# A change to a kernel

A Trainium2 kernel in raw Bass. Each change is traced through the code before it is run; then its result is given, and at the end why.

## The inputs

From the reference program:

~~~python
D_MODEL = 1024
BATCH = 1
SEQ = 512
DEPTH = 1
D_FF = 2816
FOX_HEADS = 8
FOX_HEAD_DIM = 64
FOX_WIDTH = FOX_HEADS * FOX_HEAD_DIM
Q_BLOCK = 128
GLA_HEADS = 4
GLA_DK = 64
GLA_DV = 128
GLA_KEY_WIDTH = GLA_HEADS * GLA_DK
GLA_VAL_WIDTH = GLA_HEADS * GLA_DV
GLA_GATE_RANK = 16
GLA_TAU = 16.0
GLA_CHUNK = 64
NORM_EPS = 1e-6
IN_SPLITS = [FOX_WIDTH, FOX_WIDTH, FOX_WIDTH, FOX_HEADS,
             GLA_KEY_WIDTH, GLA_KEY_WIDTH, GLA_VAL_WIDTH, GLA_GATE_RANK, GLA_VAL_WIDTH,
             D_MODEL, D_MODEL]
D_IN = sum(IN_SPLITS)
IN_OFFSETS = [sum(IN_SPLITS[:i + 1]) for i in range(len(IN_SPLITS) - 1)]
kernel_name = "hybrid_fox_gla_gated_macaron"
_drawn_inputs = setup_inputs
def setup_inputs(seed: int = 0) -> dict:
    key = jax.random.key(seed)
    ks = jax.random.split(key, 24)
    L = DEPTH
    def w(k, shape, fan_in):
        return jax.random.normal(k, shape, jnp.float32) * fan_in ** -0.5
    def gain(k, n):
        return 1.0 + 0.05 * jax.random.normal(k, (L, n), jnp.float32)
    return {
        "x": jax.random.normal(ks[0], (BATCH, SEQ, D_MODEL), jnp.float32),
        "ffn1_pre_g": gain(ks[1], D_MODEL),
        "ffn1_w_gate": w(ks[2], (L, D_MODEL, D_FF), D_MODEL),
        "ffn1_w_up": w(ks[3], (L, D_MODEL, D_FF), D_MODEL),
        "ffn1_w_down": w(ks[4], (L, D_FF, D_MODEL), D_FF),
        "ffn1_post_g": gain(ks[5], D_MODEL),
        "mix_pre_g": gain(ks[6], D_MODEL),
        "w_in": w(ks[7], (L, D_MODEL, D_IN), D_MODEL),
        "b_forget": 0.1 * jax.random.normal(ks[8], (L, FOX_HEADS), jnp.float32),
        "w_alpha_up": w(ks[9], (L, GLA_GATE_RANK, GLA_KEY_WIDTH), GLA_GATE_RANK),
        "b_alpha": 0.1 * jax.random.normal(ks[10], (L, GLA_KEY_WIDTH), jnp.float32),
        "gla_norm_g": gain(ks[11], GLA_VAL_WIDTH),
        "w_branch_fox": w(ks[12], (L, FOX_WIDTH, D_MODEL), FOX_WIDTH),
        "w_branch_gla": w(ks[13], (L, GLA_VAL_WIDTH, D_MODEL), GLA_VAL_WIDTH),
        "w_out": w(ks[14], (L, D_MODEL, D_MODEL), D_MODEL),
        "mix_post_g": gain(ks[15], D_MODEL),
        "ffn2_pre_g": gain(ks[16], D_MODEL),
        "ffn2_w_gate": w(ks[17], (L, D_MODEL, D_FF), D_MODEL),
        "ffn2_w_up": w(ks[18], (L, D_MODEL, D_FF), D_MODEL),
        "ffn2_w_down": w(ks[19], (L, D_FF, D_MODEL), D_FF),
        "ffn2_post_g": gain(ks[20], D_MODEL),
    }
def setup_inputs(seed=0):
    import zlib
    import numpy as np
    out = dict(_drawn_inputs(seed))
    spreads = {}
    factors = {'ffn2_post_g': 3.743}
    for name, (base, spread) in spreads.items():
        noise = np.random.default_rng([zlib.crc32(name.encode()), seed]).standard_normal(out[name].shape)
        drawn = base * np.exp(spread * noise) if base else spread * noise
        out[name] = __import__('jax').numpy.asarray(drawn.astype(out[name].dtype))
    for name, factor in factors.items():
        out[name] = (out[name] * factor).astype(out[name].dtype)
    return out
~~~

## The kernel

This version passes the check below. Parts that the changes do not touch are left out, as marked.

~~~python
from contextlib import ExitStack
import concourse.bass as bass
from concourse import mybir
F32 = mybir.dt.float32
F32R = mybir.dt.float32r
ACT = mybir.ActivationFunctionType
ALU = mybir.AluOpType
AX = mybir.AxisListType
P = 128
N = 512
D = 1024
FF = 2816
KD, KF, TT = D // P, FF // P, N // P
HALF = D // 2
UNIT = 1024
SLOTS = 4
EPS = 1e-6
FOX_H, FOX_D = 8, 64
GLA_H, GLA_DK, GLA_DV, CHUNK = 4, 64, 128, 64
# ... lines 20 to 25 left out
FFN_UNITS = 2 * KF + KF
U_FFN1 = 0
U_MIX = U_FFN1 + FFN_UNITS
(U_SMALL, U_FV, U_GV, U_FILL, U_GATE, U_OUT, U_FFN2) = [
    U_MIX + x for x in (0, 4, 8, 12, 25, 49, 57)]
INPUT = U_FILL - U_MIX
FIRST = (("k", 0), ("q", 0), ("k", 1))
FILLERS = (("q", 1), ("gq", 0), ("gq", 1), ("gk", 0), ("gk", 1), ("k", 2), ("q", 2), ("k", 3), ("q", 3),
# ... lines 34 to 40 stand in the diff
T_GR = (0, 1, 2, 3)
QS, KH, KL = (0, 1), (2, 4), (3, 5)
def slot(u):
    return u % SLOTS
def arrivals(u):
    return 16 * (u // SLOTS + 1)
A_FFN1, A_OUT, A_FFN2 = 0, KF, KF + KD
TILES = 2
PAIRS = 2
def macaron_layer(nc, h_store, x_t, g1cols, x, w1g, w1u, w1d, g1post, gmpre, w_in, b_forget, w_alpha, b_alpha,
                  gla_g, w_bf, w_bg, w_out, gmpost, g2pre, w2g, w2u, w2d, g2post, out):
    with ExitStack() as ctx:
        def sb(name, shape, dt=F32):
            return ctx.enter_context(nc.sbuf_tensor(name, shape, dt))
        def sem(name):
            return ctx.enter_context(nc.semaphore(name))
# ... lines 57 to 64 stand in the diff
        sb("h_rest", [P, D])
        u_hi = sb("u_hi", [P, KD, N], F32R)
        u_lo = sb("u_lo", [P, KD, N], F32R)
# ... lines 68 to 74 stand in the diff
        xt = arena[:, KF - KD:KF, :]
        scr = sb("scr", [P, 7 * 1024])
        silu = scr[:, 0:1024].rearrange("p (b n) -> p b n", b=2)
        scaled = scr[:, 1024:2048]
        junk = scr[:, 2048:3072]
        normed = scr[:, 3072:5120].rearrange("p (b n) -> p b n", b=2)
        rstd_all = scr[:, 3072:3584]
# ... lines 82 to 87 stand in the diff
        ga = scr[:, 3328:4352].rearrange("p (j n) -> p j n", j=2)
        gb = scr[:, 4352:5376].rearrange("p (j n) -> p j n", j=2)
        small = scr[:, 5376:5888]
        gr_tanh = small
        half_sum = scr[0:FOX_D, 5888:6400]
        pair_sum = scr[:, 6400:6912]
        fsum = scr[:, 0:N]
        w_al = scr[:, N:N + 2 * P]
# ... lines 96 to 98 left out
        part = scr[:, 2048:4096].rearrange("p (b n) -> p b n", b=4)
# ... lines 100 to 126 left out
        bank = ctx.enter_context(nc.psum_tensor("bank", [P, 8, HALF], F32))
# ... lines 128 to 137 left out
        hi_ready, lo_ready, unit_used = sem("hi_ready"), sem("lo_ready"), sem("unit_used")
        a_hi_ready, a_lo_ready = sem("a_hi_ready"), sem("a_lo_ready")
        silu_ready, hidden_ready = sem("silu_ready"), sem("hidden_ready")
# ... lines 141 to 143 left out
        normed_ready, uT_ready, uT_hi, uT_lo = sem("normed_ready"), sem("uT_ready"), sem("uT_hi"), sem("uT_lo")
# ... lines 145 to 148 left out
        gq_out, gk_out, h_kept, h_back = sem("gq_out"), sem("gk_out"), sem("h_kept"), sem("h_back")
# ... lines 150 to 166 left out
        og_raw, og_hi_ready = sem("og_raw"), sem("og_hi_ready")
        og_lo_ready, merged = sem("og_lo_ready"), sem("merged")
        gate_sig, gate_mul = sem("gate_sig"), sem("gate_mul")
# ... lines 170 to 175 stand in the diff
        for j in range(2):
            gla_steps += [("attn", 2 * j), ("attn", 2 * j + 1), ("kv", 2 * j), ("kv", 2 * j + 1),
                          ("o", 2 * j), ("ms", 2 * j), ("o", 2 * j + 1), ("ms", 2 * j + 1)]
        cum = scr[:, 2048:2560]
        def heads_of(p, tile):
            return qk[:, p % 2, tile, :]
        def pt_block(part, s):
            hh, qb = steps[s]
            first, step = (qb + 1, TT + 1) if hh % 2 == 0 else ((TT + 1) * (TT - 1 - qb), TT + 2)
            return pt[:, part, first:first + step * qb + 1:step, :]
        def pt_row(part, hh, kb):
            first = (TT + 1) * kb + kb + 1 if hh % 2 == 0 else (TT + 1) * (TT - 1 - kb)
# ... lines 188 to 220 left out
        def gbank(g):
            return bank[:, B_GLA[g % 2 if g >= 2 else 0], :]
        plain = {}
# ... lines 224 to 229 stand in the diff
        @block.sync
        def _(sp):
            def free(u, i=0):
                sp.wait_ge(lo_ready, i + (u - SLOTS + 1))
            def load(u, src, dst=None, i=0):
                free(u, i)
                dst = raw[:, slot(u), :] if dst is None else dst
                sp.dma_start(dst, src).then_inc(raw_in[slot(u)], 16)
            def tiles(u):
                return raw[:, slot(u), :].rearrange("p (k c) -> p k c", k=KD)
# ... lines 240 to 242 left out
            def ffn_loads(u0, wg, wu, wd, peel):
                with sp.Fori(peel // 4, KF // 2) as i:
                    for j in range(4):
                        w = (wg, wu)[j % 2]
                        load(u0 + j, kmajor(w, bass.ds(i * 2 * P + (j // 2) * P, P)), tiles(u0 + j), i * 4)
                with sp.Fori(0, KF // 4) as i:
                    for j in range(4):
                        load(u0 + 2 * KF + j, wd[bass.ds(i * 4 * P + j * P, P), :], None, i * 4)
                for k in range(KF // 4 * 4, KF):
                    load(u0 + 2 * KF + k, wd[k * P:(k + 1) * P, :])
# ... lines 253 to 255 left out
            first = kmajor(w1g, slice(0, P))
# ... lines 257 to 272 left out
            for u in range(U_MIX + 1, U_GATE):
# ... lines 274 to 281 left out
                else:
                    first, col = (U_FV, C_FV) if u < U_GV else (U_GV, C_GV)
# ... lines 284 to 286 left out
            with sp.Fori(0, KD // 4) as i:
                for m in range(4):
# ... lines 289 to 294 left out
                    sp.dma_start(tiles(u + 2)[:, 0:4, :], kmajor(w_bf, bass.ds(col, P))).then_inc(raw_in[slot(u + 2)], 16)
                    sp.dma_start(tiles(u + 2)[:, 4:8, :], kmajor(w_bg, bass.ds(col, P))).then_inc(second_in[m % 2], 16)
            sp.wait_ge(h_kept, 16)
            sp.wait_ge(pv_done, FOX_H)
            sp.dma_start(h[:, :, :], h_store).then_inc(h_back, 16)
            for k in range(KD):
                if k == 2:
                    free(U_OUT + k)
                    for c, arrived in ((0, raw_in[slot(U_OUT + k)]), (HALF, second_in[0])):
                        sp.dma_start(raw[:, slot(U_OUT + k), c:c + HALF],
# ... lines 305 to 311 stand in the diff
            for c in range(2):
                cols = slice(c * HALF, (c + 1) * HALF)
                sp.wait_ge(h_half, c + 1)
                sp.dma_start(out[(TT - 1) * P:N, cols], h[:, TT - 1, cols]).then_inc(out_done, 16)
            sp.wait_ge(out_done, 16 * (TT + 1))
        @block.scalar
        def _(act):
# ... lines 319 to 325 left out
            def split(u, i=0, per=0, second=None):
                act.wait_ge(raw_in[slot(u)], i * (16 * per // SLOTS) + arrivals(u))
                if second is not None:
                    act.wait_ge(*second)
                if not isinstance(i, int) or u + per * i >= SLOTS:
                    act.wait_ge(unit_used, i * per + (u - SLOTS + 1))
                nc.scalar.activation(w_hi[:, slot(u), :], raw[:, slot(u), :], ACT.Copy).then_inc(hi_ready, 1)
            def split_a(u, tile):
                nc.scalar.activation(a_hi[:, slot(u), :], tile, ACT.Copy).then_inc(a_hi_ready, 1)
# ... lines 335 to 385 left out
            def ffn(u0, layer, a0):
# ... lines 387 to 410 left out
                act.wait_ge(hidden_ready, PAIRS + layer * KF + 4)
                pair(KF // 2 - 1, True)
                ud = u0 + 2 * KF
                with act.Fori(0, 4) as i:
                    for j in range(4):
                        split(ud + j + 4, i, 4)
                        act.wait_ge(hidden_ready, i * 4 + (PAIRS + layer * KF + j + 5))
                        split_a(ud + j + 4, arena[:, bass.ds(i * 4 + (j + 4), 1), :])
                for k in (20, 21):
# ... lines 420 to 425 stand in the diff
                    nc.scalar.activation(u_hi[:, k, :], xt[:, k, :], ACT.Copy, scale=g1[:, k:k + 1]).then_inc(u0_hi, 1)
            act.wait_ge(w0_in, 16)
            nc.scalar.activation(w_hi[:, 0, 0:2 * P], raw[:, 0, 0:2 * P], ACT.Copy).then_inc(w0_hi, 1)
# ... lines 429 to 431 left out
            nc.scalar.activation(w_hi[:, 0, 2 * P:UNIT], raw[:, 0, 2 * P:UNIT], ACT.Copy).then_inc(hi_ready, 1)
            split(1)
# ... lines 434 to 500 left out
            for sl in range(SLOTS_B):
# ... lines 502 to 558 left out
                for g in gla_slots.get(sl, ()):
# ... lines 560 to 564 left out
                    if kind == "attn":
# ... lines 566 to 569 left out
                        src = gbank(g).rearrange("p (t c) -> p t c", t=TT)
# ... lines 571 to 592 left out
            def four_tiles(i, last):
                for m in range(4):
                    for j in range(3):
# ... lines 596 to 606 left out
                        mm = k // 3
                        second = (second_in[mm % 2], i * 32 + 16 * (mm // 2 + 1 + (mm + 1) % 2)) if k % 3 == 2 else None
                        split(v + 4, i, 12, second)
            with act.Fori(0, KD // 4 - 1) as i:
                four_tiles(i, False)
            four_tiles(KD // 4 - 1, True)
            act.wait_ge(merged, TILES + KD)
            for k in range(4, KD):
# ... lines 615 to 621 stand in the diff
            V = nc.vector
            def split(u, i=0, per=0):
                dve.wait_ge(hi_ready, i * per + (u + 1))
                V.tensor_tensor(w_lo[:, slot(u), :], raw[:, slot(u), :], w_hi[:, slot(u), :].bitcast(F32),
                                ALU.subtract).then_inc(lo_ready, 1)
            def split_a(a, u, tile, i=0):
                dve.wait_ge(a_hi_ready, i * 4 + (a + 1))
                V.tensor_tensor(a_lo[:, slot(u), :], tile, a_hi[:, slot(u), :].bitcast(F32),
                                ALU.subtract).then_inc(a_lo_ready, 1)
# ... lines 631 to 639 left out
            def uT_rest(q, t):
                dve.wait_ge(uT_hi, q - TT + 1)
                cols = slice(t * P, (t + 1) * P)
                V.tensor_tensor(u_lo[:, :, cols], uT_psum(t), u_hi[:, :, cols].bitcast(F32),
                                ALU.subtract).then_inc(uT_lo, 1)
            def with_gain(r, t):
                dve.wait_ge(post_ms, r + 1)
                if t == 0:
                    dve.wait_ge(g_post_in, 16 * (r // TT + 1))
                if r >= 1:
                    dve.wait_ge(h_new, r)
                V.tensor_tensor(scaled, y_tile(t), g_post.rearrange("p (b n) -> p b n", b=2), ALU.mult).then_inc(y_scaled, 1)
# ... lines 652 to 659 stand in the diff
                r, q = TT * (b - 1), TT * b
                if b == 3:
                    for t in range(TT - 1):
                        with_gain(r + t, t)
                        add(r + t, t)
                    dve.wait_ge(h_new, r + TT - 1)
                    for c in range(2):
                        cols = slice(c * HALF, (c + 1) * HALF)
                        dve.wait_ge(half_ms, c + 1)
                        V.tensor_tensor(scaled[:, cols], bank[:, 6 + c, :], g_post[:, cols], ALU.mult).then_inc(half_scaled, 1)
                    dve.wait_ge(post_rstd, r + TT)
                    dve.wait_ge(half_scaled, 2)
                    for c in range(2):
                        cols = slice(c * HALF, (c + 1) * HALF)
# ... lines 674 to 696 left out
            def ffn(u0, layer, a0):
# ... lines 698 to 735 left out
                dve.wait_ge(hidden_ready, PAIRS + layer * KF + 4)
                pair(KF // 2 - 1, True)
                ud = u0 + 2 * KF
                with dve.Fori(0, 4) as i:
                    for j in range(4):
                        split(ud + j + 4, i, 4)
                        dve.wait_ge(hidden_ready, i * 4 + (PAIRS + layer * KF + j + 5))
                        split_a(a0 + j + 4, ud + j + 4, arena[:, bass.ds(i * 4 + (j + 4), 1), :].rearrange("p o n -> p (o n)"), i)
                for k in (20, 21):
# ... lines 745 to 750 stand in the diff
            V.memset(mean_g[:, :].bitcast(F32), 1.0 / GLA_DV).then_inc(hidden_ready, PAIRS)
            dve.wait_ge(const_step, 8)
            V.tensor_copy(ident_r[:, :], ident[:, :])
            V.tensor_copy(causal[:, :], arena[:, 0, 0:P])
            V.tensor_copy(head_sel[:, :, :].rearrange("p h o -> p (h o)"), arena[:, 1, 0:2 * FOX_H]).then_inc(consts, 1)
            def u_pair(n):
                for k in (2 * n, 2 * n + 1):
                    dve.wait_ge(u0_hi, k + 1)
                    V.scalar_tensor_tensor(u_lo[:, k, :], xt[:, k, :], g1[:, k:k + 1], u_hi[:, k, :].bitcast(F32),
                                           ALU.mult, ALU.subtract).then_inc(u0_lo, 1)
# ... lines 761 to 789 left out
            for s in range(INPUT):
# ... lines 791 to 810 left out
                if s == 4:
# ... lines 812 to 814 left out
                    for j in range(2):
                        for n in range(NCH):
                            cols = slice(n * CHUNK, (n + 1) * CHUNK)
# ... lines 818 to 918 left out
            def four_tiles(i, last):
                for m in range(4):
# ... lines 921 to 931 left out
                    V.tensor_tensor(part[:, s0:s0 + 2, :], sig[:, s0:s0 + 2, :], bank[:, b0 + 2:b0 + 4, :],
                                    ALU.mult).then_inc(gate_mul, 1)
                    dve.wait_ge(gate_mul, i * 4 + (m + 1))
                    V.tensor_tensor(arena[:, bass.ds(i * 4 + m, 1), :], part[:, s0:s0 + 1, :], part[:, s0 + 1:s0 + 2, :],
                                    ALU.add).then_inc(merged, 1)
                    split(v + 6, i, 12)
            with dve.Fori(0, KD // 4 - 1) as i:
                four_tiles(i, False)
            four_tiles(KD // 4 - 1, True)
            dve.wait_ge(merged, TILES + KD)
            for k in range(4, KD):
# ... lines 943 to 949 stand in the diff
            mm = nc.tensor.matmul
            def weights(u, i=0, per=0):
                pe.wait_ge(lo_ready, i * per + (u + 1))
            def feature_product(u, dst, k_tiles=range(KD), rhs_hi=u_hi, rhs_lo=u_lo, k0=0, k1=KD - 1):
                for k in k_tiles:
                    w = slice(k * P, (k + 1) * P)
                    mm(dst, w_hi[:, slot(u), w], rhs_hi[:, k - k0, :], start=k == k0, stop=False)
                    mm(dst, w_hi[:, slot(u), w], rhs_lo[:, k - k0, :], start=False, stop=False)
                    last = mm(dst, w_lo[:, slot(u), w], rhs_hi[:, k - k0, :], start=False, stop=k == k1)
                return last
            def token_product(u, t, first, final):
                s, toks = slot(u), slice(t * P, (t + 1) * P)
                for a, w in ((a_hi, w_hi), (a_hi, w_lo), (a_lo, w_hi)):
                    for c in range(2):
                        last = mm(bank[:, 2 * t + c, :], a[:, s, toks], w[:, s, c * HALF:(c + 1) * HALF],
                                  start=first and a is a_hi and w is w_hi, stop=final and a is a_lo)
                return last
# ... lines 967 to 972 left out
            def last_units(b, u0, a0):
                q = TT * b
                for t in range(TT - 1 if b == 3 else TT):
                    for k in range(4):
                        if t == 0:
                            weights(u0 + k)
                            pe.wait_ge(a_lo_ready, a0 + k + 1)
                        last = token_product(u0 + k, t, False, k == 3)
                        if t == TT - 1:
                            last.then_inc(unit_used, 1)
                        if b < 3 and (t, k) == (2, 1):
                            transposes(q, 0)
                        if b < 3 and (t, k) == (3, 0):
                            transposes(q + 1, 1)
                    if t < TT - 1:
                        last.then_inc(y_done, 1)
            def last_tile(u0):
                toks = slice((TT - 1) * P, TT * P)
                for c in range(2):
                    cols = slice(c * HALF, (c + 1) * HALF)
                    for k in range(4):
                        s = slot(u0 + k)
                        mm(bank[:, 6 + c, :], a_hi[:, s, toks], w_hi[:, s, cols], start=False, stop=False)
                        mm(bank[:, 6 + c, :], a_hi[:, s, toks], w_lo[:, s, cols], start=False, stop=False)
                        last = mm(bank[:, 6 + c, :], a_lo[:, s, toks], w_hi[:, s, cols], start=False, stop=k == 3)
                    last.then_inc(y_half, 1)
            def first_units(b, u0, small_first=False):
                q = TT * b
                def part(j, t0, t1, final=False):
                    toks, s = slice(t0 * P, t1 * P), slot(u0 + j)
                    m = SMALL if small_first and j == 0 else P
                    if t0 == 0:
                        weights(u0 + j)
                    dst = bank[0:m, j, toks]
                    for k in range(KD):
                        w = slice(k * m, (k + 1) * m)
                        mm(dst, w_hi[:, s, w], u_hi[:, k, toks], start=k == 0, stop=False)
                        mm(dst, w_hi[:, s, w], u_lo[:, k, toks], start=False, stop=False)
                        last = mm(dst, w_lo[:, s, w], u_hi[:, k, toks], start=False, stop=k == KD - 1)
                    if final:
                        last.then_inc(unit_used, 1)
                pe.wait_ge(uT_lo, q - TT + 2)
                part(0, 0, 2)
                part(1, 0, 2)
                transposes(q + 2, 2)
                part(2, 0, 2)
                transposes(q + 3, 3)
                part(3, 0, 2)
                pe.wait_ge(uT_lo, q - TT + 4)
                for j in range(4):
                    part(j, 2, 4, True)
            def ffn(u0, layer, a0, b):
                if layer:
                    first_units(b - 1, u0)
                else:
                    earliest_units()
                with pe.Fori(1, KF // 2) as i:
                    for j in range(4):
                        if j % 2 == 0:
                            pe.wait_ge(hidden_ready, i * 2 + (layer * KF + j // 2 + 1))
                        weights(u0 + j, i, 4)
                        feature_product(u0 + j, bank[:, j, :]).then_inc(unit_used, 1)
                ud = u0 + 2 * KF
                def down(k, i=0, first=False):
                    weights(ud + k, i, 4)
                    pe.wait_ge(a_lo_ready, i * 4 + (a0 + k + 1))
                    for n, t in enumerate((0, 2, 3, 1)):
                        if first and t < 2:
                            pe.wait_ge(hidden_ready, PAIRS + layer * KF + KF - 1 + t)
                        last = token_product(ud + k, t, first, False)
                    last.then_inc(unit_used, 1)
                for k in range(4):
                    down(k, first=k == 0)
                with pe.Fori(0, 3) as i:
                    for j in range(4, 8):
                        down(j, i)
# ... lines 1049 to 1054 stand in the diff
                    for j in range(2):
                        dst, w = bank[:, j, :], [slice(k * P, (k + 1) * P) for k in range(KD)]
                        pe.wait_ge(u0_hi, ks[1] + 1)
                        if n == 0 and j == 0:
                            pe.wait_ge(w0_hi, 1)
                        else:
                            pe.wait_ge(hi_ready, j + 1)
# ... lines 1062 to 1090 left out
            for s in range(4, INPUT):
# ... lines 1092 to 1100 left out
                first, banks = (U_FV, FV_BANKS) if v < U_GV else (U_GV, GV_BANKS)
                for kk in range(2):
                    k = 2 * (v - first) + kk
                    w = slice(kk * HALF, (kk + 1) * HALF)
                    for t in range(TT):
                        toks = slice(t * P, (t + 1) * P)
                        dst = bank[:, banks[t], :]
# ... lines 1108 to 1116 left out
            for sl in range(SLOTS_B):
                if sl < NS:
                    hh, qb = steps[sl]
                    kend, toks, p, e = (qb + 1) * P, slice(qb * P, (qb + 1) * P), hh // 2, hh % 2
                    dst = bank[:, B_S[sl % 2], 0:kend]
# ... lines 1122 to 1137 left out
                for g in gla_slots.get(sl, ()):
# ... lines 1139 to 1176 left out
                    if kind == "o":
# ... lines 1178 to 1183 left out
                        for c in range(1, NCH):
                            cols = slice(c * CHUNK, (c + 1) * CHUNK)
# ... lines 1186 to 1217 left out
            with pe.Fori(0, KD // 4) as i:
                for m in range(4):
# ... lines 1220 to 1228 left out
                    feature_product(v + 2, bank[:, b0 + 2, :], range(4), of_hi, of_lo, 0, 3).then_inc(fox_used, 1)
                    pe.wait_ge(og_lo_ready, GLA_H)
                    feature_product(v + 2, bank[:, b0 + 3, :], range(4, 8), og_hi, og_lo, 4, 7).then_inc(unit_used, 1)
            for k in range(4):
                weights(U_OUT + k)
                pe.wait_ge(a_lo_ready, A_OUT + k + 1)
                for t in (2, 3, 0, 1):
                    if k == 0:
                        pe.wait_ge(merged, TILES + (KD - 1 if t >= 2 else KD))
# ... lines 1238 to 1245 stand in the diff
            G.memset(half_neg[:, :], -0.5).then_inc(const_step, 1)
            G.memset(ident[:, :], 0.0).then_inc(const_step, 1)
            G.memset(arena[:, 0, 0:P], 0.0).then_inc(const_step, 1)
            sel = arena[:, 1, 0:2 * FOX_H]
            G.memset(sel, 0.0).then_inc(const_step, 1)
            pool.wait_ge(const_step, 4)
            G.affine_select(out=ident[:, :], in_=ident[:, :], compare_op=ALU.not_equal, fill=1.0, base=0,
# ... lines 1253 to 1282 left out
            for n in range(GLA_H):
                pool.wait_ge(attn_copied, 2 * n + 2)
                for c in range(2):
                    rows = slice(c * CHUNK, (c + 1) * CHUNK)
                    blk = intra[rows, n % 2, :, rows]
                    G.affine_select(out=blk, in_=blk, compare_op=ALU.is_ge, fill=0.0, base=0,
                                    pattern=[[0, TT], [1, CHUNK]], channel_multiplier=-1).then_inc(attn_masked, 1)
            pool.wait_ge(og_lo_ready, GLA_H)
            pool.wait_ge(fox_lo, FOX_H // 2)
            G.dma_start(g_pre, gain(g2pre)).then_inc(g_pre_in, 16)
            G.dma_start(g_post, gain(gmpost)).then_inc(g_post_in, 16)
# ... lines 1294 to 1299 stand in the diff
            G.tensor_scalar(ve_half[:, 0:1], ms_half[:, 0:1], 4 * EPS, None, ALU.add).then_inc(half_ve, 1)
            pool.wait_ge(half_ms, 2)
            pool.wait_ge(half_ve, 1)
            G.tensor_tensor(ve_half[:, 1:2], ve_half[:, 0:1], ms_half[:, 1:2], ALU.add).then_inc(half_ve, 1)
            pool.wait_ge(half_ve, 2)
            n = 3 * TT - 1
            G.tensor_tensor(rstd_post[:, n:n + 1], ve_half[:, 1:2], half_neg[:, :], ALU.pow).then_inc(post_rstd, 1)
# ... lines 1307 to 1309 left out
def kernel(**inputs):
# ... lines 1311 to 1325 left out
    h_store = nc.dram_tensor("h_store", (N, D), F32).ap().rearrange("(t p) d -> p t d", p=P)
# ... lines 1327 to 1329 left out
~~~

## The check

Each version is built for the chip and then run in the instruction-level simulator with its race detector on. The run must end, and the outputs must be finite and agree with the reference within bounds. A version can fail by a data race, a semaphore race, a deadlock, NaN or inf, wrong values, a read of memory that it has not written, or a refusal by the build. The simulator fills memory that was never written with NaN and refuses most reads of bytes that still belong to an earlier tile.

## Change 1, to the kernel above

~~~diff
--- before.py
+++ after.py
@@ -34,7 +34,15 @@
            ("gr", 0), ("gr", 1), ("gr", 2), ("gr", 3))
 FV_BANKS, GV_BANKS = (4, 5, 6, 7), (0, 1, 2, 3)
 B_Z, B_S, B_PT, B_OT, B_FILL, B_GLA = 0, (4, 5), (7, 3), 0, 6, (1, 2)
-U_END = U_FFN2 + FFN_UNITS
+CLASSIC = 2
+QP = KF // 2 - CLASSIC
+STEPS = 7
+U_STR = U_FFN2 + 4 * CLASSIC
+U_DOWN2 = U_STR + STEPS * QP
+U_END = U_DOWN2 + KF
+TOK = N // 2
+BY, BW, BX = ((4, 5), (2, 3)), (6, 7), (0, 1)
+T_3, T_2, T_1, T_4 = range(4)
 MASKED = -1e30
 T_GV, T_GQ, T_GK, T_KST = 12, 16, 18, 20
 T_OG = (T_GK, T_GQ, T_GK + 1, T_GQ + 1)
@@ -57,8 +65,11 @@
         raw = sb("raw", [P, SLOTS, UNIT])
         w_hi = sb("w_hi", [P, SLOTS, UNIT], F32R)
         w_lo = sb("w_lo", [P, SLOTS, UNIT], F32R)
+        with ExitStack() as later:
+            tc = later.enter_context(nc.sbuf_tensor("tc", [P, 4, 2, KD // 2, TOK], F32R))
         a_hi = sb("a_hi", [P, SLOTS, N], F32R)
         a_lo = sb("a_lo", [P, SLOTS, N], F32R)
+        og = sb("og", [P, KD, N], F32R)
         with ExitStack() as later:
             pt = later.enter_context(nc.sbuf_tensor("pt", [P, 2, TT * (TT + 1), P], F32R))
         h = sb("h", [P, TT, D])
@@ -68,7 +79,6 @@
         with ExitStack() as later:
             qk = later.enter_context(nc.sbuf_tensor("qk", [P, 2, 6, N], F32R))
         arena = sb("arena", [P, KF, N])
-        og = sb("og", [P, KD, N], F32R)
         og_hi, og_lo = og[:, 0:GLA_H, :], og[:, GLA_H:KD, :]
         values = og[:, :, :].rearrange("p a n -> p (a n)").rearrange("p (k h b d) -> p k h b d", k=TT, h=FOX_H, b=2)
         of_hi, of_lo = a_hi, a_lo
@@ -82,6 +92,14 @@
         rstd_diag = scr[:, 3584:4096]
         g_pre = scr[:, 5120:6144]
         g_post = scr[:, 6144:7168]
+        both = scr[:, 1024:3072].rearrange("p (m f n) -> p m f n", m=2, f=2)
+        snaps = scr[:, 3072:4608].rearrange("p (s m n) -> p s m n", s=3, m=2)
+        s3_sum = scr[:, 4608:5632].rearrange("p (m k c) -> p m k c", m=2, k=KD // 2)
+        u_sum = arena[:, KF - KD:KF, :]
+        t_sum = arena[:, 6:14, :].rearrange("p a n -> p (a n)").rearrange("p (t k n) -> p t k n", t=4, k=KD // 2)
+        raw_b = h[:, :, :].rearrange("p t d -> p (t d)")
+        pair_raw = [raw[:, :, :].rearrange("p s n -> p (s n)").rearrange("p (m k c) -> p m k c", m=2, k=KD),
+                    raw_b.rearrange("p (m k c) -> p m k c", m=2, k=KD)]
         probs = [scr[:, 0:P], scr[:, P:3 * P], scr[:, 3 * P:6 * P], scr[:, 6 * P:10 * P]]
         intra = scr[:, 1280:2304].rearrange("p (b t c) -> p b t c", b=2, t=TT)
         state = scr[:, 2304:3328].rearrange("p (n v) -> p n v", n=NCH)
@@ -170,6 +188,11 @@
         out_done = sem("out_done")
         y_half, half_ms, half_ve, half_scaled, h_half = (
             sem("y_half"), sem("half_ms"), sem("half_ve"), sem("half_scaled"), sem("h_half"))
+        pair_in = [sem("pair_in0"), sem("pair_in1")]
+        down_in = [sem(f"down_in{i}") for i in range(SLOTS)]
+        u_whole, t_whole, t_hi_ready, t_lo_ready = sem("u_whole"), sem("t_whole"), sem("t_hi_ready"), sem("t_lo_ready")
+        w_sum, snap_done, quad_ready, quad_silu, quad_hidden = (
+            sem("w_sum"), sem("snap_done"), sem("quad_ready"), sem("quad_silu"), sem("quad_hidden"))
         steps = [(hh, qb) for hh in range(FOX_H) for qb in range(TT)]
         NS = len(steps)
         gla_steps = [("kst", 0), ("kst", 1)]
@@ -224,6 +247,24 @@
         for u0, units in ((U_MIX + 1, FIRST), (U_FILL, FILLERS)):
             for m, (kind, n) in enumerate(units):
                 plain[u0 + m] = {"k": C_FK, "q": C_FQ, "gq": C_GQ, "gk": C_GK, "gr": C_GR}[kind] + n * P
+        def w_block(q, f, kh):
+            return pair_raw[q % 2][:, :, kh * KD // 2:(kh + 1) * KD // 2, f * P:(f + 1) * P]
+        def w_source(q, n):
+            return (w_block(q, 0, 0), s3_sum, w_block(q, 0, 0), w_block(q, 0, 1), w_block(q, 1, 0), w_block(q, 1, 1),
+                    w_block(q, 0, 1))[n]
+        def w_slot(w, u):
+            return w[:, slot(u), :].rearrange("p (m k c) -> p m k c", m=2, k=KD // 2)
+        SUMS = {"S3": 1, "S1": 2, "S2": 3, "S4": 4}
+        def summed(q, name):
+            return w_sum, 4 * q + SUMS[name]
+        def str_unit(q, n):
+            return U_STR + STEPS * q + n
+        def y_pair(q):
+            return bank[:, BY[q % 2][0]:BY[q % 2][1] + 1, 0:TOK]
+        w_pair, x_pair = bank[:, BW[0]:BW[1] + 1, 0:TOK], bank[:, BX[0]:BX[1] + 1, 0:TOK]
+        def raw_down2(n):
+            src = raw_b.rearrange("p (s n) -> p s n", s=SLOTS) if n < SLOTS else raw
+            return src[:, slot(U_DOWN2 + n), :]
         def kmajor(w, cols):
             return w[:, cols].rearrange("(k p) c -> p k c", p=P)
         block = ctx.enter_context(nc.Block())
@@ -305,7 +346,31 @@
                                      w_out[k * P:(k + 1) * P, c:c + HALF]).then_inc(arrived, 16)
                 else:
                     load(U_OUT + k, w_out[k * P:(k + 1) * P, :])
-            ffn_loads(U_FFN2, w2g, w2u, w2d, 0)
+            for j in range(4 * CLASSIC):
+                f = j // 2 * P
+                load(U_FFN2 + j, kmajor((w2g, w2u)[j % 2], slice(f, f + P)), tiles(U_FFN2 + j))
+            sp.wait_ge(normed_ready, 2 * TT)
+            sp.dma_start(h_store, h[:, :, :]).then_inc(h_kept, 16)
+            for q in range(QP):
+                if q == 0:
+                    sp.wait_ge(lo_ready, U_STR)
+                elif q == 1:
+                    sp.wait_ge(h_kept, 32)
+                else:
+                    sp.wait_ge(lo_ready, str_unit(q - 2, STEPS))
+                cols = slice((q + CLASSIC) * 2 * P, (q + CLASSIC + 1) * 2 * P)
+                for m, w in enumerate((w2g, w2u)):
+                    sp.dma_start(pair_raw[q % 2][:, m, :, :], kmajor(w, cols)).then_inc(pair_in[q % 2], 16)
+            for n in range(KF):
+                if n < SLOTS:
+                    sp.wait_ge(lo_ready, str_unit(QP - 2, STEPS))
+                elif n < 2 * SLOTS:
+                    sp.wait_ge(lo_ready, str_unit(QP - 1, STEPS))
+                else:
+                    sp.wait_ge(lo_ready, U_DOWN2 + n - SLOTS + 1)
+                if n == 2 * SLOTS:
+                    sp.dma_start(h[:, :, :], h_store).then_inc(h_back, 16)
+                sp.dma_start(raw_down2(n), w2d[n * P:(n + 1) * P, :]).then_inc(down_in[slot(U_DOWN2 + n)], 16)
             for t in range(TT - 1):
                 sp.wait_ge(h_new, 8 + t + 1)
                 sp.dma_start(out[t * P:(t + 1) * P, :], h[:, t, :]).then_inc(out_done, 16)
@@ -420,6 +485,81 @@
                     split(ud + k)
                     act.wait_ge(hidden_ready, PAIRS + layer * KF + k + 1)
                     split_a(ud + k, arena[:, k, :])
+            def pair_hi(q, n):
+                u = str_unit(q, n)
+                act.wait_ge(pair_in[q % 2], 32 * (q // 2 + 1))
+                if n in (1, 2, 4, 6):
+                    act.wait_ge(*summed(q, {1: "S3", 2: "S2", 4: "S1", 6: "S4"}[n]))
+                act.wait_ge(unit_used, u - SLOTS + 1)
+                nc.scalar.activation(w_slot(w_hi, u), w_source(q, n), ACT.Copy).then_inc(hi_ready, 1)
+            def down_hi(n):
+                u = U_DOWN2 + n
+                act.wait_ge(down_in[slot(u)], 16 * (n // SLOTS + 1))
+                act.wait_ge(unit_used, u - SLOTS + 1)
+                nc.scalar.activation(w_hi[:, slot(u), :], raw_down2(n), ACT.Copy).then_inc(hi_ready, 1)
+                if n < 2 * CLASSIC:
+                    act.wait_ge(hidden_ready, PAIRS + KF + n + 1)
+                else:
+                    act.wait_ge(quad_hidden, 3 * (n // 2 - CLASSIC) + 3)
+                split_a(u, arena[:, n, :])
+            def snapshot(q, n, src):
+                act.wait_ge(unit_used, str_unit(q, n + 1))
+                if q:
+                    act.wait_ge(quad_ready, 3 * (q - 1) + n + 1)
+                nc.scalar.activation(snaps[:, n, :, :], src, ACT.Copy).then_inc(snap_done, 1)
+            def silu_quads(q, n):
+                if n == 0:
+                    act.wait_ge(quad_ready, 3 * q + 1)
+                    tile, src = both[:, 0, 0, 0:TOK], both[:, 0, 0, 0:TOK]
+                elif n == 1:
+                    act.wait_ge(quad_ready, 3 * q + 3)
+                    tile, src = both[:, 0, 1, :], both[:, 0, 1, :]
+                else:
+                    act.wait_ge(unit_used, str_unit(q, STEPS))
+                    if q:
+                        act.wait_ge(quad_hidden, 3 * q)
+                    tile, src = both[:, 0, 0, TOK:N], bank[:, BY[q % 2][0], 0:TOK]
+                nc.scalar.activation(tile, src, ACT.Silu).then_inc(quad_silu, 1)
+            def t_hi(n, t):
+                act.wait_ge(t_whole, n + 1)
+                nc.scalar.activation(tc[:, t, 0, :, :], t_sum[:, t, :, :], ACT.Copy).then_inc(t_hi_ready, 1)
+            def ffn2():
+                for j in range(4 * CLASSIC):
+                    i, jj = j // 4, j % 4
+                    if jj % 2 == 0:
+                        act.wait_ge(unit_used, U_FFN2 + j + 1)
+                        nc.scalar.activation(silu[:, jj // 2, :], bank[:, jj, :], ACT.Silu).then_inc(silu_ready, 1)
+                    if i < CLASSIC - 1:
+                        split(U_FFN2 + j + 4)
+                    else:
+                        t_hi(jj, (T_3, T_1, T_2, T_4)[jj])
+                        pair_hi(0, jj)
+                for q in range(QP):
+                    for n in range(STEPS):
+                        if q and n == 0:
+                            silu_quads(q - 1, 1)
+                            silu_quads(q - 1, 2)
+                        if n == 1:
+                            snapshot(q, 0, y_pair(q))
+                        if n == 2:
+                            snapshot(q, 1, w_pair)
+                        if n == 3:
+                            snapshot(q, 2, y_pair(q))
+                        if n == 5:
+                            silu_quads(q, 0)
+                        if n == 0:
+                            if q:
+                                pair_hi(q, 3)
+                        elif n <= 3:
+                            pair_hi(q, n + 3)
+                        elif q < QP - 1:
+                            pair_hi(q + 1, n - 4)
+                        else:
+                            down_hi(n - 4)
+                silu_quads(QP - 1, 1)
+                silu_quads(QP - 1, 2)
+                for n in range(3, KF):
+                    down_hi(n)
             def u_pair(n):
                 act.wait_ge(xt_in[n], 16)
                 for k in (2 * n, 2 * n + 1):
@@ -615,7 +755,7 @@
                 split(U_OUT + k)
                 split_a(U_OUT + k, arena[:, k, :])
             boundary(2, U_FFN2)
-            ffn(U_FFN2, 1, A_FFN2)
+            ffn2()
             boundary(3, None)
         @block.vector
         def _(dve):
@@ -652,8 +792,8 @@
             def add(r, t):
                 dve.wait_ge(y_scaled, r + 1)
                 dve.wait_ge(post_rstd, r + 1)
-                if r == TT:
-                    dve.wait_ge(h_back, 16)
+                if r in (TT, 2 * TT):
+                    dve.wait_ge(h_back, 16 * (r // TT))
                 V.scalar_tensor_tensor(h[:, t, :], scaled, rstd_post[:, r:r + 1], h[:, t, :],
                                        ALU.mult, ALU.add).then_inc(h_new, 1)
             def boundary(b, u_next):
@@ -745,6 +885,104 @@
                     split(ud + k)
                     dve.wait_ge(hidden_ready, PAIRS + layer * KF + k + 1)
                     split_a(a0 + k, ud + k, arena[:, k, :])
+            def pair_sum_of(q, name):
+                a11, a12, a21, a22 = w_block(q, 0, 0), w_block(q, 0, 1), w_block(q, 1, 0), w_block(q, 1, 1)
+                out, x, y, op = {"S3": (s3_sum, a11, a21, ALU.subtract), "S1": (a21, a21, a22, ALU.add),
+                                 "S2": (a11, a21, a11, ALU.subtract), "S4": (a12, a12, a11, ALU.subtract)}[name]
+                if name == "S3":
+                    dve.wait_ge(pair_in[q % 2], 32 * (q // 2 + 1))
+                    if q:
+                        dve.wait_ge(lo_ready, str_unit(q - 1, 2))
+                elif name == "S1":
+                    dve.wait_ge(*summed(q, "S3"))
+                elif name == "S2":
+                    dve.wait_ge(*summed(q, "S1"))
+                    dve.wait_ge(lo_ready, str_unit(q, 1))
+                else:
+                    dve.wait_ge(*summed(q, "S2"))
+                    dve.wait_ge(lo_ready, str_unit(q, 4))
+                V.tensor_tensor(out, x, y, op).then_inc(w_sum, 1)
+            def pair_lo(q, n):
+                u = str_unit(q, n)
+                dve.wait_ge(hi_ready, u + 1)
+                V.tensor_tensor(w_slot(w_lo, u), w_source(q, n), w_slot(w_hi, u).bitcast(F32),
+                                ALU.subtract).then_inc(lo_ready, 1)
+            def down_lo(n):
+                u = U_DOWN2 + n
+                dve.wait_ge(hi_ready, u + 1)
+                V.tensor_tensor(w_lo[:, slot(u), :], raw_down2(n), w_hi[:, slot(u), :].bitcast(F32),
+                                ALU.subtract).then_inc(lo_ready, 1)
+                split_a(A_FFN2 + n, u, arena[:, n, :])
+            def quads(q, n):
+                snap, dst, src = ((0, both[:, :, 0, 0:TOK], x_pair), (1, both[:, :, 1, TOK:N], y_pair(q)),
+                                  (2, both[:, :, 1, 0:TOK], w_pair))[n]
+                dve.wait_ge(unit_used, str_unit(q, n + 4))
+                dve.wait_ge(snap_done, 3 * q + snap + 1)
+                if q:
+                    dve.wait_ge(quad_hidden, 3 * (q - 1) + (2, 1, 1)[n])
+                V.tensor_tensor(dst, snaps[:, snap, :, :], src, ALU.add).then_inc(quad_ready, 1)
+            def quad_mul(q, n):
+                f = 2 * (q + CLASSIC)
+                if n == 0:
+                    dve.wait_ge(quad_silu, 3 * q + 2)
+                    V.tensor_tensor(arena[:, f + 1, :], both[:, 0, 1, :], both[:, 1, 1, :], ALU.mult).then_inc(quad_hidden, 1)
+                elif n == 1:
+                    V.tensor_tensor(arena[:, f, 0:TOK], both[:, 0, 0, 0:TOK], both[:, 1, 0, 0:TOK],
+                                    ALU.mult).then_inc(quad_hidden, 1)
+                else:
+                    dve.wait_ge(quad_silu, 3 * q + 3)
+                    V.tensor_tensor(arena[:, f, TOK:N], both[:, 0, 0, TOK:N], bank[:, BY[q % 2][1], 0:TOK],
+                                    ALU.mult).then_inc(quad_hidden, 1)
+            def t_lo(n, t):
+                dve.wait_ge(t_hi_ready, n + 1)
+                V.tensor_tensor(tc[:, t, 1, :, :], t_sum[:, t, :, :], tc[:, t, 0, :, :].bitcast(F32),
+                                ALU.subtract).then_inc(t_lo_ready, 1)
+            def ffn2():
+                for j in range(4 * CLASSIC):
+                    i, jj = j // 4, j % 4
+                    if jj % 2:
+                        dve.wait_ge(unit_used, U_FFN2 + j + 1)
+                        dve.wait_ge(silu_ready, KF + j // 2 + 1)
+                        V.tensor_tensor(arena[:, j // 2, :], silu[:, jj // 2, :], bank[:, jj, :],
+                                        ALU.mult).then_inc(hidden_ready, 1)
+                    if i < CLASSIC - 1:
+                        split(U_FFN2 + j + 4)
+                        continue
+                    t_lo(jj, (T_3, T_1, T_2, T_4)[jj])
+                    if jj == 0:
+                        pair_sum_of(0, "S3")
+                        pair_sum_of(0, "S1")
+                    pair_lo(0, jj)
+                    if jj == 0:
+                        pair_sum_of(0, "S2")
+                    if jj == 3:
+                        pair_sum_of(0, "S4")
+                for q in range(QP):
+                    last = q == QP - 1
+                    for n in range(STEPS):
+                        if n == 0 and q:
+                            pair_lo(q, 3)
+                            pair_sum_of(q, "S4")
+                            quad_mul(q - 1, 0)
+                            quad_mul(q - 1, 1)
+                        if 1 <= n <= 3:
+                            pair_lo(q, n + 3)
+                            if n == 1 and q:
+                                quad_mul(q - 1, 2)
+                            if n > 1 and not last:
+                                pair_sum_of(q + 1, ("S3", "S1")[n - 2])
+                        if n >= 4:
+                            quads(q, n - 4)
+                            if last:
+                                down_lo(n - 4)
+                            else:
+                                pair_lo(q + 1, n - 4)
+                                if n == 4:
+                                    pair_sum_of(q + 1, "S2")
+                for n in range(3):
+                    quad_mul(QP - 1, n)
+                for n in range(3, KF):
+                    down_lo(n)
             V.memset(eps_t[:, :], 4 * EPS).then_inc(merged, TILES)
             V.memset(bias_small[:, :], 0.0).then_inc(bias_set, 1)
             V.memset(c_neg[:, :].bitcast(F32), 0.0)
@@ -943,7 +1181,7 @@
                 split(U_OUT + k)
                 split_a(A_OUT + k, U_OUT + k, arena[:, k, :])
             boundary(2, U_FFN2)
-            ffn(U_FFN2, 1, A_FFN2)
+            ffn2()
             boundary(3, None)
         @block.tensor
         def _(pe):
@@ -1049,6 +1287,65 @@
                 down(16)
                 down(17)
                 last_units(b, ud + 18, a0 + 18)
+            def moving(n, part, k):
+                if n in (0, 3, 6):
+                    kh, th = {0: (0, 0), 3: (1, 0), 6: (1, 1)}[n]
+                    return (u_hi, u_lo)[part][:, kh * KD // 2 + k, th * TOK:(th + 1) * TOK]
+                return tc[:, {1: T_3, 2: T_2, 4: T_1, 5: T_4}[n], part, k, :]
+            def product(q, n, m):
+                u = str_unit(q, n)
+                b = (BY[q % 2], BW, BY[q % 2], BX, BY[q % 2], BW, BY[q % 2])[n][m]
+                dst, first = bank[:, b, 0:TOK], n in (0, 1, 3)
+                for k in range(KD // 2):
+                    w = slice((m * KD // 2 + k) * P, (m * KD // 2 + k + 1) * P)
+                    mm(dst, w_hi[:, slot(u), w], moving(n, 0, k), start=first and k == 0, stop=False, skip_group_check=True)
+                    mm(dst, w_hi[:, slot(u), w], moving(n, 1, k), start=False, stop=False, skip_group_check=True)
+                    last = mm(dst, w_lo[:, slot(u), w], moving(n, 0, k), start=False, stop=k == KD // 2 - 1, skip_group_check=True)
+                return last
+            def ffn2():
+                first_units(2, U_FFN2)
+                for j in range(4, 4 * CLASSIC):
+                    if j % 2 == 0:
+                        pe.wait_ge(hidden_ready, PAIRS + KF + j // 2 - 1)
+                    weights(U_FFN2 + j)
+                    feature_product(U_FFN2 + j, bank[:, j % 4, :]).then_inc(unit_used, 1)
+                for q in range(QP):
+                    for n in range(STEPS):
+                        if n == 0 and q == 1:
+                            pe.wait_ge(hidden_ready, PAIRS + KF + 4)
+                        elif n == 0 and q >= 2:
+                            pe.wait_ge(quad_hidden, 3 * (q - 1))
+                        elif n == 1 and q:
+                            pe.wait_ge(quad_ready, 3 * q)
+                        elif n == 2:
+                            pe.wait_ge(snap_done, 3 * q + 1)
+                        elif n == 3 and q == 0:
+                            pe.wait_ge(hidden_ready, PAIRS + KF + 3)
+                        elif n == 4:
+                            pe.wait_ge(snap_done, 3 * q + 3)
+                        elif n == 6:
+                            pe.wait_ge(quad_ready, 3 * q + 2)
+                        if q == 0 and n in (1, 2, 4, 5):
+                            pe.wait_ge(t_lo_ready, {1: 1, 4: 2, 2: 3, 5: 4}[n])
+                        weights(str_unit(q, n))
+                        product(q, n, 0)
+                        product(q, n, 1).then_inc(unit_used, 1)
+                def down(k, i=0, first=False):
+                    weights(U_DOWN2 + k, i, 4)
+                    pe.wait_ge(a_lo_ready, i * 4 + (A_FFN2 + k + 1))
+                    for t in (0, 1, 3, 2):
+                        if first and t >= 2:
+                            pe.wait_ge(*((quad_hidden, 3 * QP) if t == 2 else (quad_ready, 3 * QP)))
+                        last = token_product(U_DOWN2 + k, t, first, False)
+                    last.then_inc(unit_used, 1)
+                for k in range(4):
+                    down(k, first=k == 0)
+                with pe.Fori(0, 3) as i:
+                    for j in range(4, 8):
+                        down(j, i)
+                down(16)
+                down(17)
+                last_units(3, U_DOWN2 + 18, A_FFN2 + 18)
             def earliest_units():
                 for n in range(KD // 2):
                     ks = (2 * n, 2 * n + 1)
@@ -1238,8 +1535,8 @@
                     last = token_product(U_OUT + k, t, k == 0, False)
                 last.then_inc(unit_used, 1)
             last_units(2, U_OUT + 4, A_OUT + 4)
-            ffn(U_FFN2, 1, A_FFN2, 3)
-            last_tile(U_FFN2 + FFN_UNITS - 4)
+            ffn2()
+            last_tile(U_END - 4)
         @block.gpsimd
         def _(pool):
             G = nc.gpsimd
@@ -1294,6 +1591,20 @@
             between(1, False)
             pool.wait_ge(y_scaled, 2 * TT)
             G.dma_start(g_post, gain(g2post)).then_inc(g_post_in, 16)
+            def quarter(a, kh, th):
+                return a[:, kh * KD // 2:(kh + 1) * KD // 2, th * TOK:(th + 1) * TOK]
+            pool.wait_ge(uT_lo, 2 * TT)
+            for kh, th in ((0, 1), (1, 1), (0, 0), (1, 0)):
+                G.tensor_tensor(quarter(u_sum, kh, th), quarter(u_hi, kh, th).bitcast(F32), quarter(u_lo, kh, th).bitcast(F32),
+                                ALU.add).then_inc(u_whole, 1)
+            b11, b12, b21, b22 = quarter(u_sum, 0, 0), quarter(u_sum, 0, 1), quarter(u_sum, 1, 0), quarter(u_sum, 1, 1)
+            pool.wait_ge(u_whole, 4)
+            G.tensor_tensor(t_sum[:, T_3, :, :], b22, b12, ALU.subtract).then_inc(t_whole, 1)
+            G.tensor_tensor(t_sum[:, T_1, :, :], b12, b11, ALU.subtract).then_inc(t_whole, 1)
+            pool.wait_ge(t_whole, 2)
+            G.tensor_tensor(t_sum[:, T_2, :, :], b22, t_sum[:, T_1, :, :], ALU.subtract).then_inc(t_whole, 1)
+            pool.wait_ge(t_whole, 3)
+            G.tensor_tensor(t_sum[:, T_4, :, :], b21, t_sum[:, T_2, :, :], ALU.subtract).then_inc(t_whole, 1)
             for t in range(TT - 1):
                 post(2 * TT + t, True)
             pool.wait_ge(half_ms, 1)
~~~

### Trace

1. Diff, in order.
- Constants: CLASSIC=2, QP=9, STEPS=7. U_MIX=66, U_FFN2=123, U_STR=131, U_DOWN2=194, U_END=216. Bank sets are BY (4,5)/(2,3), BW (6,7), BX (0,1).
- SBUF: `tc` overlays what is allocated next, and `og` moves up.
- Views: `both`, `snaps`, `s3_sum` in scr; `u_sum`, `t_sum` in arena; `raw_b` is h.
- Semaphores: pair_in[2], down_in[4], u_whole, t_whole, t_hi/t_lo_ready, w_sum, snap_done, three quad ones.
- Helpers: w_block, w_source, summed, raw_down2.
- SP: 8 classic loads, h to h_store, 9 pair loads, 22 down loads, h reloaded.
- ACT, DVE, PE: `ffn2` replaces layer 1 of `ffn`; `add` waits h_back 32 at r=8.
- Pool: u sums and four T sums.

2. Space and overlay. `tc` is 4·2·4·256·4 = 32768 B. a_hi (8192) + a_lo (8192) + og (16384) = 32768 B, an exact cover. pt is 20480 B over h (16384) + h_rest (4096), unchanged. T_3 lies in a_hi, T_2 in a_lo, T_1 and T_4 in og. The first `t_hi` comes after `act.wait_ge(unit_used, U_FFN2 + j + 1)` at j=4, so the output product has finished with a_hi/a_lo and og.

3. Does a down split hit a live T? `down_hi(0)` waits unit_used ≥ 191, meaning unit 190 (q=8, n=3) is done. T_3 was last read at n=1 and T_2 at n=2. T_1 and T_4 are in og, which the down phase does not write. Closed by `act.wait_ge(unit_used, u - SLOTS + 1)`.

4. Arithmetic. Sources are n0 a11, n1 S3=a11−a21, n2 S2=a21+a22−a11, n3 a12, n4 S1, n5 a22, n6 S4=a12−S2. T_1=b12−b11, T_2=b22−T_1, T_3=b22−b12, T_4=b21−T_2.
- Y = P1, then +S2·T_2, then +S1·T_1, then +S4·b22, which is C12.
- C11 = snap0 + X. C22 = snap1 (S3·T_3) + Y after n4. C21 = snap2 + W, where W = S3·T_3 + a22·T_4.
This is the Winograd form, with T_4's sign absorbed. The destinations in `both` match.

5. PSUM. n=0,1,3 have start at k=0, each product in its own bank, so cleared bits hurt no open sum; n=2,4,5,6 add on set bits. n2 waits snap_done 3q+1, n4 waits 3q+3, n6 waits quad_ready 3q+2, n1 waits quad_ready 3q. Y for q≥2 waits quad_hidden 3(q−1), covering q−2. q=1 needs banks 2,3 from classic tile 3: hidden_ready 28 = 2+22+4. q=0 n3 needs tile 2: 27. Both counts fit. `silu_quads(q,2)` and `quad_mul(q,2)` read different banks of Y.

6. Scratch. both is 1024:3072, snaps 3072:4608, s3_sum 4608:5632. Does s3_sum damage g_pre (5120:6144)? S3 waits pair_in, whose load follows `sp.wait_ge(normed_ready, 2 * TT)`; g_pre has served by then. snaps slot n waits quad_ready 3(q−1)+n+1, its reader. `quads` waits quad_hidden with (2,1,1), matching mul 1 for f=0 and mul 0 for f=1.

7. Arena. t_sum is tiles 6..13, u_sum 14..21. Pool waits uT_lo 8, after the output splits. `quad_mul(1)` writes 6,7 after all t_hi/t_lo. Pool read-after-writes go through u_whole 4, t_whole 2 and t_whole 3. The t_hi order T_3,T_1,T_2,T_4 agrees with PE's counts 1,3,2,4 for n=1,2,4,5.

8. Pair sums. S1 overwrites a21 after S3; S2 overwrites a11 after lo_ready str_unit(q,1); S4 overwrites a12 after str_unit(q,4). ACT's waits S3→1, S2→3, S1→2, S4→4 match the DVE emission order. Pair loads: q≥2 waits lo_ready str_unit(q−2,7), so pair_in for q was waited on before q+2 increments it. q=1 into h waits h_kept 32.

9. Progress. q=0: ACT snapshot 0 needs 132 and PE unit 131 has its weights. pair_hi(1,0) needs unit_used 135, given by n3. DVE S3(1) needs SP's q=1 load, held only by h_kept. PE n6 needs quad_ready 2, from DVE n=5. Middle q=4 has the same offsets. Last q=8: down_hi(0) needs 191 and load n=0, which SP issues at lo_ready 187. No cycle appears.

10. Down loads. n<4 go to raw_b after lo_ready ≥ str_unit(7,7)=187. n=4..7 go to raw after lo_ready ≥ str_unit(8,7)=194. The data regions are free: q=7 used h, q=8 used raw. For n=8, lo_ready ≥ 199 covers the buffer reuse, and the h reload follows the last raw_b read.

11. Are the increments of down_in ordered? Slots: n=0 and n=4 both give slot(194)=slot(198)=2, hence both increment down_in[2]. ACT's `act.wait_ge(down_in[slot(u)], 16 * (n // SLOTS + 1))` for n=0 asks ≥16. Load n=4 is released by lo_ready 194, meaning unit 193's low part, `pair_lo(8, 6)`. Unit 194, whose hi split carries the ≥16 wait, is not in that count. ACT reaches `down_hi(0)` right after pair_hi(8,6), while DVE and SP may pass 194 at the same time. SP never waits on down_in itself.

12. Does queue order save it? Both transfers are issued by SP. The Trainium skill's DMA page says completion is not FIFO per issuing engine and that two DMAs in flight sharing a semaphore can fill each other's counts. So ≥16 for n=0 can be met partly by n=4's increments. The same holds for n=1/5, 2/6 and 3/7. The kernel's other rings do not do this: `free(u)` holds lo_ready ≥ u−3, so unit u−4 was already waited on. From n=8 on the down loads do the same.

13. Down matmuls, briefly. Banks 0,1 are free by quad_ready 26; 2,3 by DVE order before a_lo_ready 31; 6,7 by quad_ready 27; 4,5 by quad_hidden 27. h_back 32 at r=8 is right. last_tile(212) is U_DOWN2+18.

14. Weighing. Algebra, overlays, PSUM and progress close. The remaining fault is down_in: loads n=4..7 increment semaphores whose ≥16 waits for n=0..3 nothing orders before them. In time, the first loads have a whole q step to land, so values would likely be right, but the ordering is absent on every schedule. The forecast is a semaphore race, the main doubt being whether the detector orders DMAs from one queue.

Verdict before the run: it fails with a semaphore race (chance of passing: 24 in 100).

### Result

The version failed with a semaphore race.

~~~text
SemaphoreRace: SP (I-396) increments semaphore 225:down_in2 from 16 to 32 and is not ordered after Activation (I-1791)'s wait for it >= 16, which can be met by SP (I-388) (incremented it to 16) and also by this update: on hardware the wait may pass after either.
~~~

## Trying a fix

Steps 11 and 12 found it: I-388 fits load n=0 and I-396 load n=4, both on `down_in[2]`. `str_unit(QP - 1, STEPS)` is 194, one short of unit 194's own low part. The repair must hold each of n=4..7 until lo_ready counts unit `U_DOWN2 + n - SLOTS`.

~~~diff
--- before.py
+++ after.py
@@ -365,6 +365,4 @@
                 if n < SLOTS:
                     sp.wait_ge(lo_ready, str_unit(QP - 2, STEPS))
-                elif n < 2 * SLOTS:
-                    sp.wait_ge(lo_ready, str_unit(QP - 1, STEPS))
                 else:
                     sp.wait_ge(lo_ready, U_DOWN2 + n - SLOTS + 1)
~~~

Loads n=4..7 now wait for lo_ready 195..198. Each count follows `down_lo(n - SLOTS)`, its hi_ready wait and hence the Activation wait for 16. The counts exceed 194, so `raw` is still free. `down_lo(0)` to `down_lo(3)` need only loads 0 to 3, so no cycle forms. `pair_in` is already ordered through lo_ready of step 7 two pairs back. A fault in left-out lines or in the values, hidden so far, is the remaining risk. Chance of passing: 82 in 100.

The patched version passed the check.

The run confirms that holding loads n=4..7 for lo_ready 195 to 198 removes the race; the patched version was not run on a chip. The patch cures the fault and gives up the earlier release at 194. "must hold each of n=4..7 until lo_ready counts" is too strong: SP could instead keep the release at 194 and also wait for `down_in[slot(U_DOWN2 + n)]` ≥ 16 before each of these loads, which orders it after the counted increments.

## Why change 1 failed

An increment that a wait did not count is safe when it is ordered after the wait or after the increments that the wait counted. The message names the first, and SP's code supplies neither. Before the change, `load` went through `free(u)`, which protected the wait and the buffer together.

By the rule that step 12 takes from the skill, a chip could pass ≥16 with part of load n=0 missing and split stale bytes of `raw_b`. That needs one DMA engine to be still busy with load n=0, released at 187, when another has finished its part of load n=4, released at 194; it was not run.

The trace in hindsight. The forecast was right. Step 11 decided it, by setting the release count against unit 194's own wait, and step 12 closed the escape through queue order.

Step 6's "g_pre has served by then" rests partly on boundary code that is left out. The result settles step 14's doubt: the checker does not take issue by SP alone as ordering two DMAs against another engine's wait. The trace named no second fault, and the patched version showed none.

To carry over. When a load's release is loosened because its destination buffer is free early, check separately that the new load's increment is ordered after the consumer's wait for the previous load on the same semaphore, or after the increments which that wait counted.
